# A change to a kernel

A Trainium2 kernel in Tile for eight cores. Each change is traced through the code before it is run; then its result is given, and at the end why.

## The inputs

From the reference program:

~~~python
D_MODEL = 2048
BATCH = 1
SEQ = 256
DEPTH = 2
BLOCK_Q = 128
RMS_EPS = 1e-6
ROPE_THETA = 10000.0
MASK_VALUE = -1e30
DA_HEADS = 8
DA_QK_DIM = 128
DA_V_DIM = 2 * DA_QK_DIM
DA_WIDTH = DA_HEADS * DA_V_DIM
LAMBDA_STD = 0.1
SB_HEADS = 16
SB_HEAD_DIM = 128
SB_WIDTH = SB_HEADS * SB_HEAD_DIM
SEGMENT_SIZES = (
    2 * DA_HEADS * DA_QK_DIM,
    2 * DA_HEADS * DA_QK_DIM,
    DA_WIDTH,
    DA_WIDTH,
    SB_WIDTH,
    SB_WIDTH,
    SB_WIDTH,
    SB_WIDTH,
    D_MODEL,
    D_MODEL,
)
IN_COLS = sum(SEGMENT_SIZES)
kernel_name = "hybrid_diffattn_stickbreaking_gated"
_drawn_inputs = setup_float32
def setup_float32(seed: int = 0) -> dict:
    key = jax.random.key(0)
    ks = jax.random.split(key, 13)
    f32 = jnp.float32
    x = jax.random.normal(ks[0], (BATCH, SEQ, D_MODEL), f32)
    norm_gain = 1.0 + 0.02 * jax.random.normal(ks[1], (DEPTH, D_MODEL), f32)
    w_in = jax.random.normal(ks[2], (DEPTH, D_MODEL, IN_COLS), f32) * D_MODEL ** -0.5
    qk_q_gain = 1.0 + 0.02 * jax.random.normal(ks[3], (DEPTH, DA_QK_DIM), f32)
    qk_k_gain = 1.0 + 0.02 * jax.random.normal(ks[4], (DEPTH, DA_QK_DIM), f32)
    lambda_q1 = LAMBDA_STD * jax.random.normal(ks[5], (DEPTH, DA_QK_DIM), f32)
    lambda_k1 = LAMBDA_STD * jax.random.normal(ks[6], (DEPTH, DA_QK_DIM), f32)
    lambda_q2 = LAMBDA_STD * jax.random.normal(ks[7], (DEPTH, DA_QK_DIM), f32)
    lambda_k2 = LAMBDA_STD * jax.random.normal(ks[8], (DEPTH, DA_QK_DIM), f32)
    subln_gain = 1.0 + 0.02 * jax.random.normal(ks[9], (DEPTH, DA_V_DIM), f32)
    w_branch_a = jax.random.normal(ks[10], (DEPTH, DA_WIDTH, D_MODEL), f32) * DA_WIDTH ** -0.5
    w_branch_b = jax.random.normal(ks[11], (DEPTH, SB_WIDTH, D_MODEL), f32) * SB_WIDTH ** -0.5
    w_out = jax.random.normal(ks[12], (DEPTH, D_MODEL, D_MODEL), f32) * D_MODEL ** -0.5
    return {"x": x, "norm_gain": norm_gain, "w_in": w_in,
            "qk_q_gain": qk_q_gain, "qk_k_gain": qk_k_gain,
            "lambda_q1": lambda_q1, "lambda_k1": lambda_k1,
            "lambda_q2": lambda_q2, "lambda_k2": lambda_k2,
            "subln_gain": subln_gain, "w_branch_a": w_branch_a,
            "w_branch_b": w_branch_b, "w_out": w_out}
def setup_float32(seed=0):
    import zlib
    import numpy as np
    out = dict(_drawn_inputs(seed))
    spreads = {}
    factors = {'norm_gain': 3.514,
     'qk_q_gain': 8.0,
     'qk_k_gain': 8.0,
     'lambda_k2': 7.793,
     'subln_gain': 8.0}
    for name, (base, spread) in spreads.items():
        noise = np.random.default_rng([zlib.crc32(name.encode()), seed]).standard_normal(out[name].shape)
        drawn = base * np.exp(spread * noise) if base else spread * noise
        out[name] = __import__('jax').numpy.asarray(drawn.astype(out[name].dtype))
    for name, factor in factors.items():
        out[name] = (out[name] * factor).astype(out[name].dtype)
    return out
def setup_inputs():
    return {k: jnp.asarray(v).astype(jnp.bfloat16) for k, v in setup_float32(0).items()}
~~~

## The kernel

This version passes the check below.

~~~python
import math
import ml_dtypes
import numpy as np
import concourse.bass as bass
from concourse import mybir
F32 = mybir.dt.float32
F32R = mybir.dt.float32r
F16 = mybir.dt.float16
BF = mybir.dt.bfloat16
I32 = mybir.dt.int32
AF = mybir.ActivationFunctionType
OP = mybir.AluOpType
AX = mybir.AxisListType
PE, ACT, DVE, POOL, SP = (
    mybir.EngineType.PE,
    mybir.EngineType.Activation,
    mybir.EngineType.DVE,
    mybir.EngineType.Pool,
    mybir.EngineType.SP,
)
EPS = 1e-6
NEG = -1e30
SCALE = 128**-0.5
def input_shard_spec():
    c = ("core_a", "core_b", "hbm")
    return {
        "w_branch_a": (None, None, c),
        "w_branch_b": (None, None, c),
        "w_out": (None, None, c),
    }
def _tables():
    d = 128
    inv = np.exp(-(np.arange(0, d, 2, dtype=np.float32) / d) * np.float32(math.log(10000.0))).astype(np.float32)
    ang = np.arange(256, dtype=np.float32)[:, None] * inv[None, :]
    t = np.stack([np.cos(ang), np.sin(ang)], 1).astype(np.float32)
    return np.ascontiguousarray(t.reshape(2, 128, 2, 64).transpose(1, 0, 2, 3)).astype(np.float32)
def _consts():
    i = np.arange(128)
    ident = np.eye(128, dtype=np.float32)
    causal = np.where(i[None, :] <= i[:, None], 0.0, NEG).astype(np.float32)
    strict_t = np.where(i[:, None] < i[None, :], 0.0, NEG).astype(np.float32)
    tri = np.where(i[:, None] >= i[None, :], -1.0, 0.0).astype(np.float32)
    ones = -np.ones((128, 128), np.float32)
    bf = np.ascontiguousarray(np.stack([ident, causal, strict_t, tri, ones], 1)).astype(ml_dtypes.bfloat16)
    return ident, bf
def kernel(tc, ins, outs):
    nc = tc.nc
    cos_sin = nc.inline_tensor(_tables(), name="rope_tables")
    f32c, bfc = _consts()
    const_np = nc.inline_tensor(f32c, name="const_mats")
    const_bf = nc.inline_tensor(bfc, name="const_bf")
    nc.scalar.preload_act_table_set("natural_log_exp_and_others")
    from contextlib import ExitStack
    with ExitStack() as st:
        one = st.enter_context(tc.tile_pool(name="one", bufs=1))
        wp = st.enter_context(tc.tile_pool(name="wp", bufs=16))
        tp2 = st.enter_context(tc.tile_pool(name="tp2", bufs=6))
        w32p = st.enter_context(tc.tile_pool(name="w32p", bufs=4))
        wk = st.enter_context(tc.tile_pool(name="wk", bufs=1))
        wk2 = st.enter_context(tc.tile_pool(name="wk2", bufs=2))
        sm = st.enter_context(tc.tile_pool(name="sm", bufs=4))
        ps = st.enter_context(tc.tile_pool(name="ps", bufs=1, space=bass.MemoryType.PSUM))
        def ptile(tag, shape=(128, 512), dt=F32, bufs=2):
            return ps.tile(list(shape), dt, tag=tag, name=tag, bufs=bufs)
        hg16 = [one.tile([128, 8, 256], F16, name=f"hg16_{b}") for b in range(2)]
        hg32 = [one.tile([128, 8, 257], F32R, name=f"hg32_{b}") for b in range(2)]
        gua = [one.tile([128, 8, 256], F16, name=f"gua{b}") for b in range(2)]
        gub = [one.tile([128, 8, 256], F16, name=f"gub{b}") for b in range(2)]
        gy = [one.tile([128, 8, 256], F16, name=f"gy{b}") for b in range(2)]
        gx = [t[:].bitcast(BF) for t in gua]
        G = [list(range(8))]
        NS = 4 * 3 + 4 + 2 + 2
        shared = [t[:] for grp in (hg16, hg32, gua, gub, gy) for t in grp]
        cc = st.enter_context(tc.collective(replica_groups=G, shared_outs=shared, sems=NS))
        st.enter_context(tc.manual_schedule(engines={PE, SP, POOL}))
        sems = list(cc.sems)
        def bcast(dst, src):
            s = sems.pop(0)
            inc = cc.remote_dma_broadcast_einops(dst, src, remote_sem=s, repeat="R p f -> S p R f")
            cc.wait_inc(s, inc, acquire=[dst])
        xt = [wp.tile([128, 2048], BF, tag="w", name=f"xt{b}") for b in range(2)]
        ident = one.tile([128, 128], F32, name="ident")
        bmat = one.tile([128, 5, 128], BF, name="bmat")
        nones = one.tile([128, 128], F32, name="nones")
        warm = wk.tile([128, 512], BF, tag="sz", name="warm")
        nc.vector.memset(warm[:], 0.0)
        nc.vector.memset(nones[:], -1.0)
        grow = one.tile([32, 128], BF, name="grow")
        grow2 = one.tile([14, 128], BF, name="grow2")
        cs = one.tile([128, 2, 2, 64], F32, name="cs")
        xo_in = one.tile([128, 2, 256], BF, name="xo_in")
        gains = one.tile([128, 2, 256], BF, name="gains")
        nc.scalar.dma_start(ident[:], const_np[:, :])
        nc.scalar.dma_start(grow[:], ins["norm_gain"].rearrange("l (k p) -> (l k) p", p=128))
        for b, lo, hi in ((0, 0, 256), (0, 256, 1024), (1, 0, 256), (0, 1024, 2048), (1, 256, 2048)):
            nc.sync.dma_start(xt[b][:, lo:hi], ins["x"][0, b * 128 : (b + 1) * 128, lo:hi])
        pid = nc.sync.partition_id()
        def load_gains():
            for i, name in enumerate(("qk_q_gain", "qk_k_gain")):
                nc.sync.dma_start(
                    gains[:, i, :], ins[name].rearrange("l c -> (l c)").unsqueeze(0).to_broadcast([128, 256])
                )
            nc.sync.dma_start(cs[:], cos_sin[:, :, :, :])
        def load_late():
            nc.sync.dma_start(bmat[:], const_bf[:, :, :])
            nc.sync.dma_start(
                grow2[0:2, :], ins["norm_gain"][1, bass.ds(pid * 256, 256)].rearrange("(j p) -> j p", p=128)
            )
            nc.sync.dma_start(grow2[2:6, :], ins["subln_gain"].rearrange("l (j p) -> (l j) p", p=128))
            for i, name in enumerate(("lambda_q1", "lambda_q2", "lambda_k1", "lambda_k2")):
                nc.sync.dma_start(grow2[6 + 2 * i : 8 + 2 * i, :], ins[name][:, :])
            nc.sync.dma_start(
                xo_in[:], ins["x"][0][:, bass.ds(pid * 256, 256)].rearrange("(b p) n -> p b n", p=128)
            )
        def seg_load(l, a, b2, nm, gate):
            tiles = []
            for i in range(4):
                t = wp.tile([128, 4, 512], BF, tag="w", name=f"w{nm}{l}_{i}")
                if gate and i == 0:
                    nc.gpsimd.memset(t[:, 0, 0:2], 0.0)
                for j, s in enumerate((a, b2)):
                    nc.sync.dma_start(
                        t[:, :, j * 256 : (j + 1) * 256],
                        ins["w_in"][l][i * 512 : (i + 1) * 512, bass.ds(pid * 256 + s * 2048, 256)].rearrange(
                            "(k p) n -> p k n", p=128
                        ),
                    )
                tiles.append(t)
            return tiles
        SEG = dict(qk=(0, 1), sqk=(4, 5), v=(2, 6), z=(3, 7), g=(9, 8))
        W = [{}, {}]
        def load(l, nm, gate=False):
            if nm in SEG:
                W[l][nm] = seg_load(l, *SEG[nm], nm, gate)
                return
            W[l][nm] = []
            if nm == "ab":
                for i in range(4):
                    t = wp.tile([128, 2, 4, 256], BF, tag="w", name=f"wab{l}_{i}")
                    for j, n2 in enumerate(("w_branch_b", "w_branch_a")):
                        nc.sync.dma_start(
                            t[:, j], ins[n2][l][i * 512 : (i + 1) * 512, :].rearrange("(k p) n -> p k n", p=128)
                        )
                    W[l][nm].append(t)
            else:
                for i in range(2):
                    t = wp.tile([128, 8, 256], BF, tag="w", name=f"wo{l}_{i}")
                    for j in range(2):
                        nc.sync.dma_start(
                            t[:, j * 4 : (j + 1) * 4],
                            ins["w_out"][l][i * 1024 + j * 512 : i * 1024 + (j + 1) * 512, :].rearrange(
                                "(k p) n -> p k n", p=128
                            ),
                        )
                    W[l][nm].append(t)
        def convert0():
            W[0]["qk32"] = []
            for i in range(4):
                t = w32p.tile([128, 4, 512], F32R, tag="w32", name=f"w32_0_{i}")
                w = W[0]["qk"][i]
                nc.vector.tensor_copy(t[:, 0, :], w[:, 0, :])
                a = nc.scalar.copy(t[:, 1, :], w[:, 1, :])
                for k in (2, 3):
                    nc.gpsimd.tensor_copy(t[:, k, :], w[:, k, :])
                with tc.issue_after(a.ins):
                    prep16(0, i)
                W[0]["qk32"].append(t)
            return a
        def convert1(after_act, after_dve):
            W[1]["qk32"] = []
            for i in range(4):
                t = w32p.tile([128, 4, 512], F32R, tag="w32", name=f"w32_1_{i}")
                w = W[1]["qk"][i]
                with tc.issue_after(after_act.ins), tc.issue_after(after_dve.ins):
                    for k in range(4):
                        if k % 2:
                            nc.scalar.copy(t[:, k, :], w[:, k, :])
                        else:
                            nc.vector.tensor_copy(t[:, k, :], w[:, k, :])
                W[1]["qk32"].append(t)
        id16 = one.tile([128, 128], F16, name="id16")
        idb, mcaus, mstrict, tri, nonesb = (bmat[:, i, :] for i in range(5))
        mean256 = one.tile([128, 128], F32R, name="mean256")
        gT = one.tile([128, 16], F32, name="gT")
        g2T = one.tile([128, 14], F32, name="g2T")
        gown = g2T[:, 0:2]
        growf = tp2.tile([32, 128], F32, tag="t2k", name="growf")
        grow2f = tp2.tile([14, 128], F32, tag="t2k", name="grow2f")
        epst = one.tile([128, 1], F32, name="epst")
        nc.vector.memset(epst[:], EPS)
        xoT = [one.tile([128, 256], F32, name=f"xoT{b}") for b in range(2)]
        NR = {}
        rstd, rp, eprp, ss, diag = {}, {}, {}, {}, {}
        def prep(b):
            ss[b] = sm.tile([128, 2], F32, tag="ss0", name="ss0")
            junk = tp2.tile([128, 256], BF, tag="t2k", name="junk")
            nc.scalar.activation(junk[:, 0:256], xt[b][:, 0:256], AF.Square, accum_out=ss[b][:, 0:1])
            v = sm.tile([128, 1], F32, tag="v0", name="v0")
            nc.vector.tensor_scalar(v[:], ss[b][:, 0:1], 1.0 / 256, EPS, OP.mult, OP.add)
            nc.scalar.activation(v[:], v[:], AF.Ln)
            rs = sm.tile([128, 1], F32, tag="rs0", name="rs0")
            nc.scalar.activation(rs[:], v[:], AF.Exp, scale=-0.5)
            r = one.tile([128, 1], F32, name=f"rp{b}")
            nc.vector.tensor_scalar(r[:].bitcast(I32), rs[:].bitcast(I32), 0x7F800000, None, OP.bitwise_and)
            rp[b] = r
            dg = wk2.tile([128, 128], BF, tag="diag", name="diag")
            nc.vector.tensor_scalar(dg[:], ident[:], r[:], None, OP.mult)
            if b == 0:
                nc.vector.tensor_copy(growf[:], grow[:])
                gps = ptile("pj", bufs=3)
                nc.tensor.transpose(gps[:, 0:32], growf[:], ident[0:32, 0:32])
                nc.vector.tensor_copy(gT[:], gps[:, 0:16])
            diag[b] = dg
        def flip(b, *idx):
            for i in idx:
                tp = ptile("tr")
                for k in range(4):
                    kk = i * 4 + k
                    nc.tensor.matmul(
                        tp[:, k * 128 : (k + 1) * 128], xt[b][:, kk * 128 : (kk + 1) * 128], diag[b][:],
                        start=True, stop=True,
                    )
                if b == 0 and i % 2:
                    for k in range(4):
                        kk = i * 4 + k
                        nc.scalar.activation(
                            hg32[b][:, kk // 2, (kk % 2) * 128 : (kk % 2) * 128 + 128],
                            tp[:, k * 128 : (k + 1) * 128], AF.Copy, scale=gT[:, kk : kk + 1],
                        )
                    continue
                nc.vector.tensor_tensor(
                    hg32[b][:, 2 * i : 2 * i + 2, 0:256].rearrange("p r (j t) -> p r j t", j=2),
                    tp[:].rearrange("p (r j t) -> p r j t", r=2, j=2),
                    gT[:, i * 4 : i * 4 + 4].rearrange("p (r j) -> p r j", r=2).unsqueeze(3)
                    .to_broadcast([128, 2, 2, 128]), OP.mult,
                )
        def prep16(b, *idx):
            for i in idx:
                nc.scalar.copy(hg16[b][:, 2 * i : 2 * i + 2, :], hg32[b][:, 2 * i : 2 * i + 2, 0:256].bitcast(F32))
        def exact(b):
            r = rp[b]
            nc.scalar.activation(junkl[:, 0:1792], xt[b][:, 256:2048], AF.Square, accum_out=ss[b][:, 1:2])
            e = one.tile([128, 1], F32, name=f"eprp{b}")
            nc.vector.tensor_scalar(e[:], r[:], r[:], EPS, OP.mult, OP.mult)
            eprp[b] = e
            sv = sm.tile([128, 1], F32, tag="sv", name="sv")
            nc.vector.tensor_tensor(sv[:], ss[b][:, 0:1], ss[b][:, 1:2], OP.add)
            nc.vector.tensor_scalar(sv[:], sv[:], r[:], r[:], OP.mult, OP.mult)
            nc.vector.tensor_scalar(sv[:], sv[:], 1.0 / 2048, e[:], OP.mult, OP.add)
            nc.scalar.activation(sv[:], sv[:], AF.Ln)
            rd = one.tile([128, 1], F32, name=f"rstd0_{b}")
            nc.scalar.activation(rd[:], sv[:], AF.Exp, scale=-0.5)
            rstd[0, b] = rd
        def rows(l, b):
            n = 2 if l == 0 else 1
            dg = wk2.tile([128, 2, 128], F32, tag="dgr", name="dgr")
            for i, c in enumerate((rstd[l, b], rp[b])[:n]):
                nc.vector.tensor_scalar(dg[:, i], ident[:], c[:], None, OP.mult)
            tp = ptile("tr")
            nc.tensor.matmul(tp[:, 0 : n * 128], nones[:], dg[:, 0:n], start=True, stop=True)
            NR[l, b] = one.tile([128, n, 128], F32, name=f"NR{l}{b}")
            nc.vector.tensor_copy(NR[l, b][:], tp[:, 0 : n * 128].rearrange("p (n t) -> p n t", n=n))
        def late_consts():
            nc.vector.tensor_copy(id16[:], ident[:])
            nc.vector.tensor_scalar(mean256[:], nones[:], -1.0 / 256, None, OP.mult)
            nc.vector.tensor_copy(grow2f[:], grow2[:])
            gps = ptile("ov", bufs=1)
            nc.tensor.transpose(gps[:, 0:14], grow2f[:], ident[0:14, 0:14])
            nc.vector.tensor_copy(g2T[:], gps[:, 0:14])
            lp = sm.tile([128, 4], F32, tag="lp", name="lp", bufs=1)
            nc.vector.tensor_tensor(lp[:], g2T[:, 6:10], g2T[:, 10:14], OP.mult)
            return gps, lp
        def late_consts2(gps, lp):
            nc.tensor.matmul(gps[:, 16:20], nones[:], lp[:], start=True, stop=True)
            le = sm.tile([128, 4], F32, tag="le", name="le", bufs=1)
            nc.scalar.activation(le[:], gps[:, 16:20], AF.Exp, scale=-1.0)
            for l in range(2):
                li = 0.8 - 0.6 * math.exp(-0.3 * l)
                nlam[l] = one.tile([128, 1], F32, name=f"nlam{l}")
                nc.vector.tensor_tensor(nlam[l][:], le[:, 2 + l : 3 + l], le[:, l : l + 1], OP.subtract)
                nc.vector.tensor_scalar(nlam[l][:], nlam[l][:], li, None, OP.subtract)
                nsg[l] = one.tile([128, 2], F32, name=f"nsg{l}")
                nc.vector.tensor_scalar(nsg[l][:], g2T[:, 2 + 2 * l : 4 + 2 * l], li - 1.0, None, OP.mult)
        def own_x():
            for b in range(2):
                tp = ptile("tr")
                for j in range(2):
                    nc.tensor.matmul(
                        tp[:, j * 128 : (j + 1) * 128], xo_in[:, b, j * 128 : (j + 1) * 128], idb, start=True, stop=True
                    )
                nc.vector.tensor_copy(xoT[b][:], tp[:, 0:256])
        CT, ST, nsg, nlam = {}, {}, {}, {}
        def tables(l):
            gf = sm.tile([128, 2, 128], F32, tag="gf", name="gf", bufs=1)
            nc.gpsimd.tensor_scalar(gf[:, 0], gains[:, 0, l * 128 : (l + 1) * 128], SCALE, None, OP.mult)
            nc.gpsimd.tensor_copy(gf[:, 1], gains[:, 1, l * 128 : (l + 1) * 128])
            gfn = sm.tile([128, 2, 64], F32, tag="gfn", name="gfn", bufs=1)
            nc.gpsimd.tensor_scalar(gfn[:], gf[:, :, 64:128], -1.0, None, OP.mult)
            for b in range(2):
                CT[l, b] = one.tile([128, 2, 128], F32, name=f"CT{l}{b}")
                ST[l, b] = one.tile([128, 2, 128], F32, name=f"ST{l}{b}")
                for i in range(2):
                    nc.gpsimd.tensor_tensor(
                        CT[l, b][:, i, :].rearrange("p (h d) -> p h d", h=2), gf[:, i].rearrange("p (h d) -> p h d", h=2),
                        cs[:, b, 0:1, :].to_broadcast([128, 2, 64]), OP.mult,
                    )
                    nc.gpsimd.tensor_tensor(ST[l, b][:, i, 0:64], cs[:, b, 1, :], gfn[:, i], OP.mult)
                    nc.gpsimd.tensor_tensor(ST[l, b][:, i, 64:128], cs[:, b, 1, :], gf[:, i, 0:64], OP.mult)
        def h16(b, k):
            return hg16[b][:, k // 2, (k % 2) * 128 : (k % 2) * 128 + 128]
        def h32(b, k):
            return hg32[b][:, k // 2, (k % 2) * 128 : (k % 2) * 128 + 128]
        def chunk(t, k):
            return t[:, k // 2, (k % 2) * 128 : (k % 2) * 128 + 128]
        def projT(b, wt, mid=None):
            p = ptile("pj", bufs=3)
            for k in range(16):
                if mid and k in mid:
                    mid[k]()
                for g in range(4):
                    nc.tensor.matmul(
                        p[:, g * 128 : (g + 1) * 128], wt[k // 4][:, k % 4, g * 128 : (g + 1) * 128], h16(b, k),
                        start=(k == 0 and g == 0), stop=(k == 15 and g == 3), skip_group_check=True,
                    )
            return p
        KT, SKT, V = {}, {}, {}
        for l in range(2):
            KT[l] = wk.tile([128, 2, 256], F32, tag="KT", name="KT")
            SKT[l] = wk.tile([128, 2, 256], F16, tag="SKT", name="SKT")
            V[l] = wk.tile([128, 2, 512], F16, tag="V", name="V")
        class Blk:
            def __init__(s, l, b):
                s.l, s.b, s.nk = l, b, b + 1
                s.tok = slice(b * 128, (b + 1) * 128)
            def Q(s, *others, pre=None, mid=None):
                blks = (s,) + others
                for t in blks:
                    t.qp = ptile("pj", bufs=3)
                for i in range(4):
                    for t in blks:
                        if pre:
                            pre(i, t.b)
                        for k in range(4 * i, 4 * i + 4):
                            if mid and k in mid:
                                mid[k]()
                            nc.tensor.matmul(
                                t.qp[:], h32(t.b, k), W[s.l]["qk32"][i][:, k % 4, :], start=(k == 0), stop=(k == 15)
                            )
            def R(s):
                l, b = s.l, s.b
                sred = sm.tile([128, 1], F32, tag="sred", name="sred")
                nc.vector.tensor_reduce(
                    sred[:], hg32[b][:, :, 256:257].bitcast(F32).rearrange("p r o -> p (r o)"), AX.X, OP.add
                )
                nc.vector.tensor_scalar(sred[:], sred[:], -1.0 / 2048, eprp[b][:], OP.mult, OP.add)
                nc.scalar.activation(sred[:], sred[:], AF.Ln)
                rd = one.tile([128, 1], F32, name=f"rstd1_{b}")
                nc.scalar.activation(rd[:], sred[:], AF.Exp, scale=-0.5)
                rstd[l, b] = rd
                rows(l, b)
            def QP(s):
                l, b, p = s.l, s.b, s.qp
                r = rstd[l, b]
                r2 = sm.tile([128, 1], F32, tag="r2", name="r2")
                nc.vector.tensor_scalar(r2[:], r[:], r[:], 1.0 / 128, OP.mult, OP.mult)
                sqj = wk.tile([128, 128], F32, tag="sqj", name="sqj")
                ss4 = sm.tile([128, 4], F32, tag="ss4", name="ss4")
                for g in range(4):
                    nc.scalar.activation(
                        sqj[:], p[:, g * 128 : (g + 1) * 128], AF.Square, accum_out=ss4[:, g : g + 1]
                    )
                nc.vector.tensor_scalar(ss4[:], ss4[:], r2[:], EPS, OP.mult, OP.add)
                nc.scalar.activation(ss4[:], ss4[:], AF.Ln)
                r4 = sm.tile([128, 4], F32, tag="r4", name="r4")
                nc.scalar.activation(r4[:], ss4[:], AF.Exp, scale=-0.5)
                nc.vector.tensor_scalar(r4[:], r4[:], r[:], None, OP.mult)
                qn = tp2.tile([128, 4, 128], F32, tag="t2k", name="qn")
                nc.vector.tensor_tensor(
                    qn[:], p[:].rearrange("p (g d) -> p g d", g=4), r4[:].unsqueeze(2).to_broadcast([128, 4, 128]),
                    OP.mult,
                )
                ta = tp2.tile([128, 4, 128], F32, tag="t2k", name="ta")
                tb = tp2.tile([128, 4, 128], F32, tag="t2k", name="tb")
                def v4(t):
                    return t[:].rearrange("p (i m) d -> p i m d", i=2)
                ct, sn = CT[l, b], ST[l, b]
                nc.vector.tensor_tensor(
                    v4(ta), v4(qn), ct[:].unsqueeze(2).to_broadcast([128, 2, 2, 128]), OP.mult
                )
                for lo, ro in ((0, 64), (64, 0)):
                    nc.vector.tensor_tensor(
                        v4(tb)[:, :, :, lo : lo + 64], v4(qn)[:, :, :, ro : ro + 64],
                        sn[:, :, lo : lo + 64].unsqueeze(2).to_broadcast([128, 2, 2, 64]), OP.mult,
                    )
                nc.vector.tensor_tensor(ta[:], ta[:], tb[:], OP.add)
                s.qr = ta
            def QT(s):
                tp = ptile("tr")
                for g in range(4):
                    nc.tensor.transpose(tp[:, g * 128 : (g + 1) * 128], s.qr[:, g], ident[:])
                s.qT = wk2.tile([128, 2, 128], F32, tag="qT", name="qT")
                nc.vector.tensor_copy(s.qT[:], tp[:, 0:256].rearrange("p (m t) -> p m t", m=2))
                nc.scalar.copy(KT[s.l][:, :, s.tok], tp[:, 256:512].rearrange("p (m t) -> p m t", m=2))
            def DS(s):
                l, b, N, kT = s.l, s.b, s.nk * 128, KT[s.l]
                sc = ptile("sc")
                scv = sc[:, 0 : 2 * N].rearrange("p (m k) -> p m k", m=2)
                for m in range(2):
                    nc.tensor.matmul(scv[:, m, :], s.qT[:, m, :], kT[:, m, 0:N], start=(m == 0), stop=False,
                                     skip_group_check=True)
                    nc.tensor.matmul(scv[:, m, b * 128 : N], idb, mcaus, start=False, stop=(m == 1),
                                     skip_group_check=True)
                mx = sm.tile([128, 2], F32, tag="mx", name="mx")
                nc.vector.tensor_reduce(mx[:], scv, AX.X, OP.max, negate=True)
                pr = tp2.tile([128, 2, 256], F32, tag="t2k", name="pr")
                s2 = sm.tile([128, 2], F32, tag="s2", name="s2")
                for m in range(2):
                    nc.scalar.activation(
                        pr[:, m, 0:N], scv[:, m, :], AF.Exp, bias=mx[:, m : m + 1], accum_out=s2[:, m : m + 1]
                    )
                rc = sm.tile([128, 2], F32, tag="rc", name="rc")
                nc.vector.reciprocal(rc[:], s2[:])
                nc.vector.tensor_scalar(pr[:, 1, 0:N], pr[:, 1, 0:N], rc[:, 1:2], nlam[l][:], OP.mult, OP.mult)
                s.a16 = wk2.tile([128, 256], F16, tag="a16", name="a16")
                nc.vector.scalar_tensor_tensor(
                    s.a16[:, 0:N], pr[:, 0, 0:N], rc[:, 0:1], pr[:, 1, 0:N], OP.mult, OP.add
                )
            def AT(s):
                N = s.nk * 128
                tp = ptile("tr", (128, 512), F16)
                for kt in range(s.nk):
                    nc.tensor.transpose(tp[:, kt * 128 : (kt + 1) * 128], s.a16[:, kt * 128 : (kt + 1) * 128], id16[:])
                s.aT = wk2.tile([128, 256], F16, tag="aT", name="aT")
                nc.vector.tensor_copy(s.aT[:, 0:N], tp[:, 0:N])
            def K(s, mid=None):
                s.kp = projT(s.b, W[s.l]["sqk"], mid)
            def K2(s, o, mid):
                s.kp, o.kp = ptile("pj", bufs=3), ptile("sc")
                for i in range(4):
                    if i in mid:
                        mid[i]()
                    for t in (s, o):
                        for k in range(4 * i, 4 * i + 4):
                            for g in range(4):
                                nc.tensor.matmul(
                                    t.kp[:, g * 128 : (g + 1) * 128], W[s.l]["sqk"][i][:, k % 4, g * 128 : (g + 1) * 128],
                                    h16(t.b, k), start=(k == 0 and g == 0), stop=(k == 15 and g == 3),
                                    skip_group_check=True,
                                )
            def KP(s):
                p = s.kp
                nr = NR[s.l, s.b][:, 0:1, :].to_broadcast([128, 2, 128])
                s.sqT = wk2.tile([128, 2, 128], F16, tag="sqT", name="sqT")
                nc.vector.scalar_tensor_tensor(
                    s.sqT[:], p[:, 0:256].rearrange("p (m t) -> p m t", m=2), -SCALE, nr, OP.mult, OP.mult
                )
                nc.vector.scalar_tensor_tensor(
                    SKT[s.l][:, :, s.tok], p[:, 256:512].rearrange("p (m t) -> p m t", m=2), -1.0, nr, OP.mult, OP.mult
                )
            def SS(s):
                b, nk, N, skT = s.b, s.nk, s.nk * 128, SKT[s.l]
                s.sc = sc = ptile("sc")
                scv = sc[:, 0 : 2 * N].rearrange("p (h k q) -> p h k q", h=2, k=nk)
                for h in range(2):
                    for kt in range(nk):
                        diag = kt == b
                        nc.tensor.matmul(
                            scv[:, h, kt], skT[:, h, kt * 128 : (kt + 1) * 128], s.sqT[:, h, :],
                            start=(h == 0 and kt == 0), stop=False, skip_group_check=True,
                        )
                        if diag:
                            nc.tensor.matmul(scv[:, h, kt], idb, mstrict, start=False, stop=(h == 1),
                                             skip_group_check=True)
                zc = tp2.tile([128, 512], F32, tag="t2k", name="zc")
                nc.vector.tensor_scalar(zc[:, 0 : 2 * N], sc[:, 0 : 2 * N], 40.0, None, OP.min)
                nc.scalar.activation(zc[:, 0 : 2 * N], zc[:, 0 : 2 * N], AF.Exp)
                nc.scalar.activation(zc[:, 0 : 2 * N], zc[:, 0 : 2 * N], AF.Ln, bias=1.0)
                nc.vector.tensor_tensor(zc[:, 0 : 2 * N], zc[:, 0 : 2 * N], sc[:, 0 : 2 * N], OP.max)
                s.spt = tp2.tile([128, 2, 512], BF, tag="t2k", name="spt")
                nc.scalar.copy(s.spt[:, 0, 0 : 2 * N], zc[:, 0 : 2 * N])
                nc.vector.tensor_tensor(
                    s.spt[:, 1, 0 : 2 * N], zc[:, 0 : 2 * N], s.spt[:, 0, 0 : 2 * N], OP.subtract
                )
            def SC(s):
                nk, N, sc = s.nk, s.nk * 128, s.sc
                scv = sc[:, 0 : 2 * N].rearrange("p (h k q) -> p h k q", h=2, k=nk)
                for part in range(2):
                    spv = s.spt[:, part, 0 : 2 * N].rearrange("p (h k q) -> p h k q", h=2, k=nk)
                    for h in range(2):
                        for kt in range(nk):
                            nc.tensor.matmul(scv[:, h, kt], tri, spv[:, h, kt], start=False, stop=False,
                                             skip_group_check=True)
                            if kt == 0 and nk == 2:
                                nc.tensor.matmul(scv[:, h, 0], nonesb, spv[:, h, 1], start=False, stop=False,
                                                 skip_group_check=True)
                s.wT = wk2.tile([128, 512], F16, tag="wT", name="wT")
                nc.scalar.activation(s.wT[:, 0 : 2 * N], sc[:, 0 : 2 * N], AF.Exp)
            def Vp(s, mid=None):
                p = ptile("pj", bufs=3)
                for k in range(16):
                    if mid and k in mid:
                        mid[k]()
                    nc.tensor.matmul(p[:], h16(s.b, k), W[s.l]["v"][k // 4][:, k % 4, :], start=(k == 0),
                                     stop=(k == 15))
                nc.scalar.activation(V[s.l][:, s.b, :], p[:], AF.Copy, scale=rstd[s.l, s.b][:])
            def OUT(s):
                nk, vv = s.nk, V[s.l]
                wv = s.wT[:, 0 : 2 * nk * 128].rearrange("p (h k q) -> p h k q", h=2, k=nk)
                s.ov = ov = ptile("ov", bufs=1)
                for h in range(2):
                    for kt in range(nk):
                        nc.tensor.matmul(
                            ov[:, 256 + h * 128 : 384 + h * 128], vv[:, kt, 256 + h * 128 : 384 + h * 128],
                            wv[:, h, kt], start=(kt == 0), stop=(kt == nk - 1),
                        )
                for j in range(2):
                    for kt in range(nk):
                        nc.tensor.matmul(
                            ov[:, j * 128 : (j + 1) * 128], vv[:, kt, j * 128 : (j + 1) * 128],
                            s.aT[:, kt * 128 : (kt + 1) * 128], start=(kt == 0), stop=(kt == nk - 1),
                        )
                s.oj = wk.tile([128, 256], F32R, tag="oj", name="oj")
                nc.scalar.activation(s.oj[:], ov[:, 0:256], AF.Square)
            def RO(s):
                tp = ptile("tr")
                for j in range(2):
                    nc.tensor.matmul(tp[:, 0:128], mean256[:], s.oj[:, j * 128 : (j + 1) * 128], start=(j == 0),
                                     stop=(j == 1))
                ro = wk.tile([128, 128], F32, tag="ro", name="ro")
                nc.scalar.activation(ro[:], tp[:, 0:128], AF.Ln, bias=epst[:])
                nc.scalar.activation(ro[:], ro[:], AF.Exp, scale=-0.5)
                s.on = wk.tile([128, 2, 128], F32, tag="on", name="on")
                nc.vector.tensor_tensor(
                    s.on[:], s.ov[:, 0:256].rearrange("p (j t) -> p j t", j=2),
                    ro[:].unsqueeze(1).to_broadcast([128, 2, 128]), OP.mult,
                )
            def sig(s, p, out):
                z = tp2.tile([128, 512], F32, tag="t2k", name="z")
                nc.vector.tensor_tensor(
                    z[:].rearrange("p (g t) -> p g t", g=4), p[:].rearrange("p (g t) -> p g t", g=4),
                    NR[s.l, s.b][:, 0:1, :].to_broadcast([128, 4, 128]), OP.mult,
                )
                nc.vector.tensor_scalar(out[:], z[:], 40.0, None, OP.min)
                nc.scalar.activation(out[:], out[:], AF.Exp)
                nc.scalar.activation(out[:], out[:], AF.Ln, bias=1.0)
                nc.scalar.activation(out[:], out[:], AF.Exp, scale=-1.0)
                return z
            def Z(s, mid=None):
                p = projT(s.b, W[s.l]["z"], mid)
                nz = tp2.tile([128, 512], F32, tag="t2k", name="nz")
                z = s.sig(p, nz)
                s.sz = wk.tile([128, 512], F32, tag="sz", name="sz")
                nc.vector.scalar_tensor_tensor(
                    s.sz[:, 256:512], z[:, 256:512], -1.0, nz[:, 256:512], OP.mult, OP.mult
                )
                for j in range(2):
                    nc.vector.scalar_tensor_tensor(
                        s.sz[:, j * 128 : (j + 1) * 128], z[:, j * 128 : (j + 1) * 128], nsg[s.l][:, j : j + 1],
                        nz[:, j * 128 : (j + 1) * 128], OP.mult, OP.mult,
                    )
            def U(s):
                s.Ub()
                s.Ua()
            def Ub(s):
                b = s.b
                pay = wk.tile([128, 256], F16, tag="payb", name="payb")
                nc.vector.tensor_tensor(pay[:], s.ov[:, 256:512], s.sz[:, 256:512], OP.mult)
                bcast(gub[b][:], pay[:])
            def Ua(s):
                b = s.b
                pay = wk.tile([128, 256], F16, tag="paya", name="paya")
                nc.vector.tensor_tensor(pay[:], s.on[:].rearrange("p j t -> p (j t)"), s.sz[:, 0:256], OP.mult)
                bcast(gua[b][:], pay[:])
            def Gt(s, mid=None):
                p = projT(s.b, W[s.l]["g"], mid)
                s.gg = wk.tile([128, 512], F32, tag="gg", name="gg")
                s.sig(p, s.gg)
            def B(s, mid=None):
                b, wt = s.b, W[s.l]["ab"]
                p = ptile("pj", bufs=3)
                for i, src in enumerate((gub, gua)):
                    if i == 1 and mid:
                        mid()
                    for k in range(16):
                        for j in range(2):
                            nc.tensor.matmul(
                                p[:, i * 256 + j * 128 : i * 256 + (j + 1) * 128],
                                wt[k // 4][:, i, k % 4, j * 128 : (j + 1) * 128], chunk(src[b], k),
                                start=(i == 0 and k == 0 and j == 0), stop=(i == 1 and k == 15 and j == 1),
                                skip_group_check=True,
                            )
                yt = tp2.tile([128, 512], F32, tag="t2k", name="yt")
                nc.vector.tensor_tensor(yt[:], p[:], s.gg[:], OP.mult)
                pay = wk.tile([128, 256], F16, tag="payy", name="payy")
                nc.vector.tensor_tensor(pay[:], yt[:, 0:256], yt[:, 256:512], OP.add)
                bcast(gy[b][:], pay[:])
            def Bh(s, j):
                b, wt = s.b, W[s.l]["ab"]
                p = ptile("pj", bufs=3)
                for i, src in enumerate((gub, gua)):
                    for k in range(16):
                        nc.tensor.matmul(
                            p[:, i * 128 : (i + 1) * 128], wt[k // 4][:, i, k % 4, j * 128 : (j + 1) * 128],
                            chunk(src[b], k), start=(k == 0), stop=(k == 15),
                        )
                yt = tp2.tile([128, 2, 128], F32, tag="t2k", name="yt")
                nc.vector.tensor_tensor(
                    yt[:], p[:, 0:256].rearrange("p (i t) -> p i t", i=2),
                    s.gg[:].rearrange("p (i j t) -> p i j t", i=2, j=2)[:, :, j], OP.mult,
                )
                pay = wk2.tile([128, 128], F16, tag="payh", name="payh")
                nc.vector.tensor_tensor(pay[:], yt[:, 0], yt[:, 1], OP.add)
                bcast(gy[b][:, :, j * 128 : (j + 1) * 128], pay[:])
            def O(s):
                b, wt = s.b, W[s.l]["o"]
                p = ptile("pj", bufs=3)
                for k in range(16):
                    for j in range(2):
                        nc.tensor.matmul(
                            p[:, j * 128 : (j + 1) * 128], wt[k // 8][:, k % 8, j * 128 : (j + 1) * 128],
                            chunk(gy[b], k), start=(k == 0 and j == 0), stop=(k == 15 and j == 1),
                            skip_group_check=True,
                        )
                nc.vector.tensor_tensor(xoT[b][:], p[:, 0:256], xoT[b][:], OP.add)
                xs = wk.tile([128, 2, 128], F32, tag="xs", name="xs")
                nc.vector.scalar_tensor_tensor(
                    xs[:], xoT[b][:].rearrange("p (j t) -> p j t", j=2), -1.0,
                    NR[0, b][:, 1:2, :].to_broadcast([128, 2, 128]), OP.mult, OP.mult,
                )
                pay = wk.tile([128, 256], F16, tag="payx", name="payx")
                s.pay32 = wk.tile([128, 257], F32R, tag="payx32", name="payx32")
                for j in range(2):
                    nc.scalar.activation(pay[:, j * 128 : (j + 1) * 128], xs[:, j], AF.Copy, scale=gown[:, j : j + 1])
                    s.last_dve = nc.vector.tensor_scalar(
                        s.pay32[:, j * 128 : (j + 1) * 128], xs[:, j], gown[:, j : j + 1], None, OP.mult
                    )
                bcast(hg16[b][:], pay[:])
                s.xq = wk.tile([128, 2, 128], F32, tag="xq", name="xq")
                s.last_act = nc.scalar.activation(s.xq[:], xs[:], AF.Square)
            def OS(s):
                tp = ptile("tr")
                for j in range(2):
                    nc.tensor.matmul(tp[:, 0:1], s.xq[:, j], nones[:, 0:1], start=(j == 0), stop=(j == 1))
                nc.vector.tensor_copy(s.pay32[:, 256:257].bitcast(F32), tp[:, 0:1])
                bcast(hg32[s.b][:], s.pay32[:])
            def F(s, halves):
                b, wt = s.b, W[s.l]["o"]
                n = 256 // halves
                ps_ = [ptile("pj", bufs=3) for _ in range(halves)]
                for j in range(2):
                    hf = j * halves // 2
                    nc.tensor.matmul(
                        ps_[hf][:, j * 128 - hf * n : (j + 1) * 128 - hf * n], xoT[b][:, j * 128 : (j + 1) * 128], ident[:],
                        start=(j == 0 or halves == 2), stop=False, skip_group_check=True,
                    )
                order = list(range(0, 16, 2)) + list(range(1, 16, 2))
                for hf, p in enumerate(ps_):
                    for k in order:
                        nc.tensor.matmul(
                            p[:, 0:n], chunk(gy[b], k), wt[k // 8][:, k % 8, hf * n : (hf + 1) * n],
                            start=False, stop=(k == 15), skip_group_check=True,
                        )
                    xf = wk2.tile([128, 256], BF, tag="xf", name="xf")
                    nc.vector.tensor_copy(xf[:, 0:n], p[:, 0:n])
                    bcast(gx[b][:, :, hf * n : (hf + 1) * n], xf[:, 0:n])
                nc.sync.dma_start(
                    outs[0][0, b * 128 : (b + 1) * 128, :].rearrange("p (r f) -> p r f", r=8), gx[b]
                )
        a0, a1, c0, c1 = Blk(0, 0), Blk(0, 1), Blk(1, 0), Blk(1, 1)
        load(0, "qk")
        junkl = wp.tile([128, 2048], BF, tag="w", name="junkl")
        load_gains()
        wps = ptile("ov", bufs=1)
        def keep_warm(n):
            for _ in range(n):
                nc.tensor.matmul(wps[:], warm[:, 0:128], warm[:], start=True, stop=True)
        keep_warm(7)
        prep(0)
        for i in range(4):
            flip(0, i)
            keep_warm(1)
        prep(1)
        for i in range(4):
            flip(1, i)
            keep_warm(1)
        last = convert0()
        with tc.issue_after(last.ins):
            exact(0)
            exact(1)
        load(0, "sqk")
        load_late()
        for nm in ("v", "z", "g", "ab", "o"):
            load(0, nm)
        tables(0)
        a0.Q(a1)
        with tc.issue_after(last.ins):
            prep16(1, 0, 1, 2, 3)
        a0.QP()
        lc = []
        a0.K2(a1, {3: lambda: (rows(0, 0), rows(0, 1))})
        a0.KP()
        a1.KP()
        a1.QP()
        tables(1)
        a0.Vp({2: a0.SS, 8: lambda: (a0.QT(), lc.extend(late_consts())), 14: a1.QT})
        late_consts2(*lc)
        a0.DS()
        a1.Vp({3: a0.SC, 7: a1.SS, 10: a1.DS, 14: a0.AT})
        own_x()
        a1.SC()
        a0.OUT()
        a0.Z({3: a0.RO, 8: a1.AT})
        a0.U()
        load(1, "sqk", True)
        a1.Z()
        a1.OUT()
        a0.Gt({5: a1.RO})
        a1.U()
        a0.B()
        load(1, "qk", True)
        a1.Gt()
        a0.O()
        convert1(a0.last_act, a0.last_dve)
        a1.B(a0.OS)
        load(1, "v", True)
        c0.K()
        c0.R()
        a1.O()
        c0.KP()
        c0.SS()
        c0.Q(mid={8: lambda: (a1.OS(), [load(1, nm, nm == "z") for nm in ("z", "g", "ab", "o")]), 12: c0.SC})
        c0.QP()
        c0.Vp()
        c1.K({8: c0.QT})
        c1.R()
        c1.KP()
        c0.DS()
        c1.Q(mid={6: c1.SS, 13: c0.AT})
        c1.QP()
        c1.Vp({4: c0.OUT, 10: c0.RO, 12: c1.SC})
        c0.Z({7: c1.QT})
        c0.U()
        c1.DS()
        c0.Gt()
        c1.Z({2: c1.AT, 6: c1.OUT, 12: c1.RO})
        c1.U()
        c0.B()
        c1.Gt()
        c1.Bh(0)
        c1.Bh(1)
        c0.F(1)
        c1.F(2)
~~~

## The check

Each version is built for the chip and then run in the instruction-level simulator with its race detector on. The run must end, and the outputs must be finite and agree with the reference within bounds. A version can fail by a data race, a semaphore race, a deadlock, NaN or inf, wrong values, a read of memory that it has not written, or a refusal by the build. The simulator fills memory that was never written with NaN and refuses most reads of bytes that still belong to an earlier tile. Tile gives a tile its slot at its first write; tiles of one tag take their slots in the order in which the code first writes them, while other ready work may be reordered; a deadlock over slots is found when the kernel is built.

## Change 1, to the kernel above

~~~diff
--- before.py
+++ after.py
@@ -116,7 +116,7 @@
             tiles = []
             for i in range(4):
                 t = wp.tile([128, 4, 512], BF, tag="w", name=f"w{nm}{l}_{i}")
-                if gate and i == 0:
+                if gate and i == gate - 1:
                     nc.gpsimd.memset(t[:, 0, 0:2], 0.0)
                 for j, s in enumerate((a, b2)):
                     nc.sync.dma_start(
@@ -129,7 +129,7 @@
             return tiles
         SEG = dict(qk=(0, 1), sqk=(4, 5), v=(2, 6), z=(3, 7), g=(9, 8))
         W = [{}, {}]
-        def load(l, nm, gate=False):
+        def load(l, nm, gate=0):
             if nm in SEG:
                 W[l][nm] = seg_load(l, *SEG[nm], nm, gate)
                 return
@@ -205,22 +205,22 @@
             rp[b] = r
             dg = wk2.tile([128, 128], BF, tag="diag", name="diag")
             nc.vector.tensor_scalar(dg[:], ident[:], r[:], None, OP.mult)
-            if b == 0:
-                nc.vector.tensor_copy(growf[:], grow[:])
-                gps = ptile("pj", bufs=3)
-                nc.tensor.transpose(gps[:, 0:32], growf[:], ident[0:32, 0:32])
-                nc.vector.tensor_copy(gT[:], gps[:, 0:16])
             diag[b] = dg
+        def gains_T():
+            nc.vector.tensor_copy(growf[:], grow[:])
+            gps = ptile("pj", bufs=3)
+            nc.tensor.transpose(gps[:, 0:32], growf[:], ident[0:32, 0:32])
+            nc.vector.tensor_copy(gT[:], gps[:, 0:16])
         def flip(b, *idx):
             for i in idx:
-                tp = ptile("tr")
+                tp = ptile("tr" if i < 2 else "sc")
                 for k in range(4):
                     kk = i * 4 + k
                     nc.tensor.matmul(
                         tp[:, k * 128 : (k + 1) * 128], xt[b][:, kk * 128 : (kk + 1) * 128], diag[b][:],
                         start=True, stop=True,
                     )
-                if b == 0 and i % 2:
+                if (b == 0 and i % 2) or (b == 1 and i == 1):
                     for k in range(4):
                         kk = i * 4 + k
                         nc.scalar.activation(
@@ -676,13 +676,12 @@
                 nc.tensor.matmul(wps[:], warm[:, 0:128], warm[:], start=True, stop=True)
         keep_warm(7)
         prep(0)
-        for i in range(4):
-            flip(0, i)
-            keep_warm(1)
+        flip(0, 0)
+        gains_T()
         prep(1)
-        for i in range(4):
-            flip(1, i)
-            keep_warm(1)
+        flip(0, 1, 2, 3)
+        flip(1, 0, 1, 2, 3)
+        keep_warm(2)
         last = convert0()
         with tc.issue_after(last.ins):
             exact(0)
@@ -702,33 +701,30 @@
         a1.KP()
         a1.QP()
         tables(1)
-        a0.Vp({2: a0.SS, 8: lambda: (a0.QT(), lc.extend(late_consts())), 14: a1.QT})
-        late_consts2(*lc)
-        a0.DS()
-        a1.Vp({3: a0.SC, 7: a1.SS, 10: a1.DS, 14: a0.AT})
+        a0.Vp({2: a0.SS, 8: a0.QT, 12: lambda: lc.extend(late_consts()), 14: a1.QT})
+        a1.Vp({1: lambda: (late_consts2(*lc), a0.DS()), 4: a0.SC, 7: a1.SS, 10: a1.DS, 14: a0.AT})
         own_x()
-        a1.SC()
         a0.OUT()
-        a0.Z({3: a0.RO, 8: a1.AT})
+        a0.Z({3: a0.RO, 6: a1.SC, 12: a1.AT})
         a0.U()
-        load(1, "sqk", True)
+        load(1, "sqk", 3)
         a1.Z()
         a1.OUT()
         a0.Gt({5: a1.RO})
         a1.U()
         a0.B()
-        load(1, "qk", True)
+        load(1, "qk", 1)
         a1.Gt()
         a0.O()
         convert1(a0.last_act, a0.last_dve)
         a1.B(a0.OS)
-        load(1, "v", True)
+        load(1, "v", 1)
         c0.K()
         c0.R()
         a1.O()
         c0.KP()
         c0.SS()
-        c0.Q(mid={8: lambda: (a1.OS(), [load(1, nm, nm == "z") for nm in ("z", "g", "ab", "o")]), 12: c0.SC})
+        c0.Q(mid={8: lambda: (a1.OS(), [load(1, nm, int(nm == "z")) for nm in ("z", "g", "ab", "o")]), 12: c0.SC})
         c0.QP()
         c0.Vp()
         c1.K({8: c0.QT})
@@ -742,7 +738,7 @@
         c0.U()
         c1.DS()
         c0.Gt()
-        c1.Z({2: c1.AT, 6: c1.OUT, 12: c1.RO})
+        c1.Z({4: c1.AT, 8: c1.OUT, 13: c1.RO})
         c1.U()
         c0.B()
         c1.Gt()
~~~

### Trace

1. The diff, hunk by hunk.
   - `seg_load`: the Pool memset of two columns moves from tile 0 to tile `gate - 1` of the tag `"w"` (pool `wp`, 16 slots).
   - `load`: the default of `gate` becomes 0.
   - `prep`: the block `growf` → transpose into a `"pj"` tile → `gT` leaves the `b == 0` branch and becomes `gains_T()`.
   - `flip`: for i = 2, 3 the PSUM tag becomes `"sc"`, and (b=1, i=1) goes to ScalarE.
   - Start of the main sequence: `prep(0)`, `flip(0, 0)`, `gains_T()`, `prep(1)`, then the other flips; fewer `keep_warm`.
   - Layer 0 middle: `late_consts` goes to k=12, `late_consts2` and `a0.DS` go into `a1.Vp` at k=1, `a0.SC` to k=4, `a1.SC` into `a0.Z` at k=6, `a1.AT` to k=12.
   - `load(1, "sqk", 3)`; the other gates become 1 or `int(nm == "z")`.
   - `c1.Z`: the mids move to 4, 8 and 13.

2. The memset with gate 3. Tiles of `"w"` in order: xt 1–2, qk 3–6, junkl 7, sqk 8–11, v 12–15, z 16–19, g 20–23, ab 24–27, o 28–29, then layer 1 sqk 30–33. With 16 slots, tile 32 (i=2) waits until 16 of the tiles before it are released, the last of them tile 16, which is z0. Its last reader is `a1.Z`, k=0..3. Can Pool, held at that memset, stop `a1.Z`? Pool's work before it is the `a0.U` broadcasts, if they are issued there. The operands of `a1.Z` are `hg16[1]` and the z weights, both already produced, and a `"pj"` bank that `sig` frees on VectorE. No later Pool instruction feeds it. Tiles 30 and 31 are first written by SP DMAs and need v2 and v3, which were last read in `a1.Vp`. No cycle appears. With gate 1, `i == 0` gets the memset as before, and `int(nm == "z")` is 1 only for z.

3. PSUM tags. The banks are tr 2, pj 3, sc 2 and ov 1, eight in all, the whole of PSUM by the Trainium skill's page on PSUM. `flip` now makes `"sc"` tiles four times: (0,2), (0,3), (1,2), (1,3). Each is read by one VectorE instruction or four ScalarE copies and then freed. The next `"sc"` tile is `o.kp` in `K2`, which comes much later. No `"sc"` tile stays open across them.

4. The moved `gains_T`. Who writes `gT` before its first read? In the old code the writer was in `prep(0)`: `nc.vector.tensor_copy(gT[:], gps[:, 0:16])`, ahead of every flip. In the new main sequence the calls run `prep(0)`, `flip(0, 0)`, `gains_T()`. `prep(0)` now ends with `diag[b] = dg` and touches neither `growf` nor `gT`.

5. `flip(0, 0)` by hand: b=0, i=0, tag `"tr"`. Four matmuls use `xt[0][:, 0:128]` up to `[:, 384:512]` against `diag[0]`. The condition `(b == 0 and i % 2) or (b == 1 and i == 1)` is `0 or False`, so the ScalarE branch is skipped. The code falls to `nc.vector.tensor_tensor(hg32[0][:, 0:2, 0:256]..., tp..., gT[:, 0:4]..., OP.mult)`. That instruction reads columns 0–3 of `gT`.

6. Could another line have filled `gT[:, 0:4]` first? `gT` is made by `one.tile([128, 16], F32, name="gT")` and never memset. Its only writer anywhere is the `tensor_copy` in `gains_T`. The DMA into `grow` fills `grow`, not `gT`. `load_gains` fills `gains` and `cs`. So no write precedes the read.

7. Could Tile put the read behind the write? Dependences are recorded from the order in which the code traces instructions. A read traced before a write gives a write-after-read edge: the copy into `gT` must follow the multiply, so the tracked order holds the copy back. VectorE is not in the manual list (`engines={PE, SP, POOL}`), yet reordering of ready work cannot reverse that edge. The multiply therefore reads bytes of a tile whose slot comes only at its first write. On every schedule this is a read of memory that has not been written under that name, and the NaN that would reach `hg32[0]` chunks 0–3 is only its consequence.

8. The remaining flips come after `gains_T` and read a written `gT`. For (1,1) the ScalarE loop writes `hg32[1][:, 2:4, ...]` in four pieces of 128 columns, scaled by `gT[:, 4:8]` one column each: `kk` runs 4..7, `kk // 2` is 2, 2, 3, 3. The same values land there as before. ScalarE reading PSUM with a per-partition scale is legal.

9. The middle sequence. `late_consts` at k=12 of `a0.Vp` fills `g2T` and `lp`; the lambda at k=1 of `a1.Vp` then runs `late_consts2(*lc)`, which sets `nlam[0]` and `nsg[0]` before `a0.DS` reads `nlam[0]`. `a0.QT` at k=8 gives `qT` and `KT` first. The `"ov"` bank of `gps` is read out before `a0.OUT`.

10. `a1.SC` at k=6 of `a0.Z`. The `"sc"` order is `o.kp`, a0.SS, a0.DS, a1.SS, a1.DS, next c0.SS. Before a1.SS at k=7 the bank of a0.SS is finished by `a0.SC` at k=4. Before c0.SS the bank of a1.SS is freed by the `wT` activation in `a1.SC`, long before. `a1.OUT` reads `wT` after `a1.SC` and `aT` after `a1.AT` at k=12. The `spt` tile of a1 is held a little longer, but `a0.Z` takes its `"t2k"` tiles only after `projT` returns, when `a1.SC` has already been issued.

11. `c1.Z`: AT at 4, OUT at 8, RO at 13 keep their order, and `c1.U` follows. `c1.OUT` takes the single `"ov"` bank after `c0.RO` and `c0.U` have read it. This one holds.

12. Weighing. One fault is certain on every schedule and comes first in the run: `flip(0, 0)` multiplies by `gT` before `gains_T` has written it. Everything else checked closes. The forecast is a failure by a read of a never-written tile, whether it is reported when the tile has no slot yet or at the read itself; a report as NaN is the nearest alternative.

Verdict before the run: it reads memory that it has not written, or goes out of bounds (chance of passing: 2 in 100).

### Result

The version read memory that it had not written, or went out of bounds.

~~~text
concourse.bass_interp.WorkerFailure: Worker process crashed during simulation: 1 (exit code 1), 2 (exit code 1), 3 (exit code 1), 4 (exit code 1), 5 (exit code 1), 6 (exit code 1), 7 (exit code 1), 8 (exit code 1)
Worker 1 raised RuntimeError: Attempt to read data for sbuf tensor gT_158 (id: 29) accessed memory that's uninitialized
(The other workers' errors are in this exception's `raised`, and on stderr.)
~~~

## Trying a fix

Steps 4 to 7 found this fault: the unwritten sbuf tensor `gT_158` that worker 1 names is `gT`, which `flip(0, 0)` reads too early. A repair must place the whole of `gains_T()` before the first flip. All eight workers crashed; only worker 1's text is printed.

~~~diff
--- before.py
+++ after.py
@@ -677,6 +677,6 @@
         keep_warm(7)
         prep(0)
+        gains_T()
         flip(0, 0)
-        gains_T()
         prep(1)
         flip(0, 1, 2, 3)
~~~

The copy into `gT` is now traced before every flip, so each multiply or activation waits for it. The transpose on TensorE needs only `growf` and `ident`, and its `"pj"` bank is free, so the swap adds no cycle. The four `"sc"` flips, the gate of 3 and the moved `late_consts` run for the first time and could hide a second fault, but their slot orders close by hand. A pass is likely. Chance of passing: 90 in 100.

The patched version passed the check.

The run confirms that the new order clears the uninitialized read; the patched version was not run on a chip. The patch cures the fault. It gives up the early place of `flip(0, 0)`, whose four matmuls now queue behind the gains transpose. Only the multiply needs `gT`, so the matmuls could stay in front, with the multiply traced after `gains_T()`; a repair need not place the whole of `gains_T()` before the first flip, as was said before the run. No run tested the other hunks alone.

## Why change 1 failed

Tile takes dependences from the traced order, so a copy traced after a read can only be ordered behind it. Before the change, `prep(0)` held the sole write of `gT` under `if b == 0:` and ran ahead of every flip, which protected these reads.

By the code a chip would be harmed too (not run): the multiply would scale the first four chunks of `hg32[0]` by whatever bytes lie in that SBUF range, and the later write of the gains would not redo it.

The trace in hindsight. The forecast was right. Steps 5 to 7 decided it. Step 2 is false on one point: the bank that `a1.Z` needs is not one "that `sig` frees on VectorE". The tag `"pj"` has three banks, and its tiles run a0.Vp, a1.Vp, a0.Z, a1.Z, so `a1.Z` takes over the bank of `a0.Vp`, which the ScalarE activation into `V` frees. Nothing behind the held memset on Pool feeds that activation, so the step's conclusion stands. The result settles the doubt in step 12 over the form of the report: an uninitialized read, not NaN. The patched version keeps the other edits and passed, so together they hold in the simulator only.

To carry over. When the first write of a tile is moved, check that every instruction that reads those bytes is still traced after it.
